# A change to a kernel

A Trainium2 kernel in Tile. Each change is traced through the code before it is run; then its result is given, and at the end why.

## The inputs

From the reference program:

~~~python
D_MODEL = 1024
BATCH = 1
SEQ = 1024
DEPTH = 1
SSM_EXPAND = 2
SSM_D_INNER = SSM_EXPAND * D_MODEL
SSM_HEAD_DIM = 64
SSM_N_HEADS = SSM_D_INNER // SSM_HEAD_DIM
SSM_N_GROUPS = 4
SSM_D_STATE = 128
SSM_CONV = 4
SSM_CHUNK = 128
SSM_CONV_DIM = SSM_D_INNER + 2 * SSM_N_GROUPS * SSM_D_STATE
ATT_HEAD_DIM = 128
ATT_HEADS_PER_GROUP = 4
ATT_PATTERNS = ((128, 1), (512, 4), (2048, 16))
ATT_N_HEADS = ATT_HEADS_PER_GROUP * len(ATT_PATTERNS)
ATT_QKV_DIM = 3 * ATT_N_HEADS * ATT_HEAD_DIM
ATT_OUT_DIM = ATT_HEADS_PER_GROUP * ATT_HEAD_DIM
ATT_BLOCK = 128
ROPE_THETA = 10000.0
N_BRANCH = 2
D_FF = -(-8 * D_MODEL // (3 * 256)) * 256
IN_PROJ_SIZES = (SSM_D_INNER, SSM_CONV_DIM, SSM_N_HEADS, ATT_QKV_DIM, N_BRANCH * D_MODEL)
IN_PROJ_DIM = sum(IN_PROJ_SIZES)
EPS = 1e-6
kernel_name = "hybrid_ssd_dilated_swa_block"
_drawn_inputs = setup_inputs
def setup_inputs(seed: int = 0) -> dict:
    key = jax.random.key(seed)
    ks = jax.random.split(key, 20)
    f32 = jnp.float32
    def nrm(k, shape, scale):
        return jax.random.normal(k, shape, f32) * scale
    dt0 = jnp.exp(jax.random.uniform(ks[6], (DEPTH, SSM_N_HEADS), f32,
                                     minval=math.log(1e-3), maxval=math.log(1e-1)))
    return {
        "x": nrm(ks[0], (BATCH, SEQ, D_MODEL), 1.0),
        "norm_mix": 1.0 + nrm(ks[1], (DEPTH, D_MODEL), 0.05),
        "w_in": nrm(ks[2], (DEPTH, D_MODEL, IN_PROJ_DIM), D_MODEL ** -0.5),
        "b_gate": nrm(ks[3], (DEPTH, N_BRANCH * D_MODEL), 0.01),
        "conv_w": nrm(ks[4], (DEPTH, SSM_CONV, SSM_CONV_DIM), SSM_CONV ** -0.5),
        "conv_b": nrm(ks[5], (DEPTH, SSM_CONV_DIM), 0.01),
        "dt_bias": dt0 + jnp.log(-jnp.expm1(-dt0)),
        "a_log": jnp.log(jax.random.uniform(ks[7], (DEPTH, SSM_N_HEADS), f32, minval=1.0, maxval=16.0)),
        "d_skip": 1.0 + nrm(ks[8], (DEPTH, SSM_N_HEADS), 0.1),
        "ssm_norm": 1.0 + nrm(ks[9], (DEPTH, SSM_D_INNER), 0.05),
        "w_ssm_out": nrm(ks[10], (DEPTH, SSM_D_INNER, D_MODEL), SSM_D_INNER ** -0.5),
        "w_att_out": nrm(ks[11], (DEPTH, ATT_OUT_DIM, D_MODEL), ATT_OUT_DIM ** -0.5),
        "w_mix_out": nrm(ks[12], (DEPTH, D_MODEL, D_MODEL), D_MODEL ** -0.5),
        "norm_ffn": 1.0 + nrm(ks[13], (DEPTH, D_MODEL), 0.05),
        "w_ffn_gate": nrm(ks[14], (DEPTH, D_MODEL, D_FF), D_MODEL ** -0.5),
        "w_ffn_up": nrm(ks[15], (DEPTH, D_MODEL, D_FF), D_MODEL ** -0.5),
        "w_ffn_down": nrm(ks[16], (DEPTH, D_FF, D_MODEL), D_FF ** -0.5),
        "norm_final": 1.0 + nrm(ks[17], (D_MODEL,), 0.05),
    }
def setup_inputs(seed=0):
    import zlib
    import numpy as np
    out = dict(_drawn_inputs(seed))
    spreads = {}
    factors = {'b_gate': 28.204, 'conv_b': 7.34}
    for name, (base, spread) in spreads.items():
        noise = np.random.default_rng([zlib.crc32(name.encode()), seed]).standard_normal(out[name].shape)
        drawn = base * np.exp(spread * noise) if base else spread * noise
        out[name] = __import__('jax').numpy.asarray(drawn.astype(out[name].dtype))
    for name, factor in factors.items():
        out[name] = (out[name] * factor).astype(out[name].dtype)
    return out
~~~

## The kernel

This version passes the check below. Parts that the changes do not touch are left out, as marked.

~~~python
import math
from collections import deque
from contextlib import ExitStack
import numpy as np
import concourse.bass as bass
import concourse.tile as tile
from concourse import mybir
from concourse._compat import with_exitstack
F32 = mybir.dt.float32
F32R = mybir.dt.float32r
I32 = mybir.dt.int32
AF = mybir.ActivationFunctionType
# ... lines 13 to 15 left out
DRAM = bass.MemoryType.DRAM
P = 128
S = 1024
D = 1024
KD = D // P
DI = 2048
NH = 32
NG = 4
HG = NH // NG
CONV_DIM = 3072
NCH = S // P
DFF = 2816
KF = DFF // P
# ... lines 29 to 32 left out
QKV0 = DT0 + NH
GATE0 = QKV0 + 3 * 12 * P
STRIDE = (1, 4, 8)
ATT_SCALE = P ** -0.5
NEG = -1e30
C_ID, C_TRI, C_ONES, C_MA, C_MB, C_I2 = 0, 128, 256, 384, 896, 1024
C_W = 1056
N_SLAB = 34
K_PAD, R_PAD = 40, 24
PARTS = {"h2hi": (8192, 2048), "h2lo": (8192, 2048), "hhi": (1024, 256), "hlo": (1024, 256), "xr": (8192, 512)}
# ... lines 43 to 49 stand in the diff
    i = np.arange(P)[:, None]
    j = np.arange(P)[None, :]
    c[:, C_ID:C_ID + P] = i == j
    c[:, C_TRI:C_TRI + P] = i <= j
    c[:, C_ONES:C_ONES + P] = 1.0
    prev = np.where(j >= i, 0.0, NEG)
    diag = np.where(j <= i, 0.0, NEG)
    c[:, C_MA:C_MA + 512] = np.concatenate([prev, diag, prev, diag], axis=1)
    c[:, C_MB:C_MB + P] = np.where((j <= i) & (i % 2 == j % 2), 0.0, NEG)
    c[:64, C_I2:C_I2 + 32] = (np.arange(64)[:, None] % 32) == np.arange(32)[None, :]
    half = P // 2
    inv = (np.float32(10000.0) ** (-np.arange(half, dtype=np.float32) / np.float32(half))).astype(np.float32)
    ang = np.arange(S, dtype=np.float32)[None, :] * inv[:, None]
# ... lines 63 to 65 left out
class Buf:
# ... lines 67 to 74 left out
    def cut(self, lo, hi):
        return self.v[:, lo:hi]
    def free(self):
        self.owner.pieces.append(self.slot)
        self.slot = None
class Slot:
    def __init__(self, pool, name, width):
        self.pool, self.name, self.width, self.n = pool, name, width, 0
    def tile(self, dt):
        self.n += 1
        return self.pool.tile([P, self.width], dt, tag=self.name, bufs=1, name=f"{self.name}__{self.n}")
class Store:
    def __init__(self, pieces, pace=None):
        self.pieces = deque(pieces)
        self.pace = pace
        self.line = deque()
    def get(self, shape, dt=F32):
        return Buf(self, self.pieces.popleft(), shape, dt)
    def busy(self, n):
        p = self.pace
        return p and any(p.rd.get(s.name, (0.0, ""))[0] > p.t for s in list(self.pieces)[:n])
    def room(self, n=1):
        ticket = object()
        self.line.append(ticket)
        while self.line[0] is not ticket or len(self.pieces) < n or self.busy(n):
            yield 0.3
        self.line.popleft()
# ... lines 102 to 115 left out
        self.real, self.pace, self.kind = real, pace, kind
# ... lines 117 to 131 left out
class Pace:
# ... lines 133 to 162 left out
    def note(self, kind, op, aps, args, kw):
        c = self.cost(kind, op, aps, args, kw)
        outs = [_key(aps[0])] + ([_key(kw["accum_out"])] if "accum_out" in kw else [])
        ins = [_key(a) for a in aps[1:]]
        s = 0.0
        for k in ins + outs:
# ... lines 169 to 173 left out
        for k in outs:
# ... lines 175 to 184 left out
        for k in outs:
# ... lines 186 to 191 left out
    def spawn(self, gen, delay=0.0, prio=0):
        self.seq += 1
        self.tasks.append([self.t + delay, prio, self.seq, gen])
    def fire(self, ev):
        self.events.add(ev)
        for task in self.parked.pop(ev, []):
            task[0] = max(task[0], self.t)
            self.tasks.append(task)
    def _step(self, task):
        self.tasks.remove(task)
        while True:
# ... lines 203 to 216 left out
    def due(self):
        while True:
            ready = [k for k in self.tasks if k[0] <= self.t]
            if not ready:
                return
            self._step(min(ready, key=lambda k: (k[1], k[0], k[2])))
    def until(self, ev):
        while ev not in self.events:
            self.idle()
        self.due()
    def idle(self):
        assert self.tasks, self.parked.keys()
        self.idled = getattr(self, "idled", 0) + 1
        assert self.idled < 6000, [(k[3].gi_code.co_name, k[3].gi_frame.f_lineno, k[3].gi_yieldfrom and k[3].gi_yieldfrom.gi_code.co_name) for k in self.tasks]
        t = max(self.t, min(k[0] for k in self.tasks))
        self.stall += t - self.t
        self.t = t
        self.due()
    def drain(self):
        while self.tasks:
            self.idle()
        assert not self.parked, self.parked.keys()
@with_exitstack
def hybrid_block(ctx, tc, x, norm_mix, w_in, b_gate, conv_w, conv_b, dt_bias, a_log, d_skip, ssm_norm,
                 w_ssm_out, w_att_out, w_mix_out, norm_ffn, w_ffn_gate, w_ffn_up, w_ffn_down, norm_final,
                 consts, rope, out):
    pace = Pace()
# ... lines 244 to 246 left out
    w_ffn_gate, w_ffn_up, w_ffn_down = w_ffn_gate[0], w_ffn_up[0], w_ffn_down[0]
    kpool = ctx.enter_context(tc.tile_pool(name="kpool", bufs=1))
    cpool = ctx.enter_context(tc.tile_pool(name="cpool", bufs=1))
    dr = ctx.enter_context(tc.tile_pool(name="dr", bufs=1, space=DRAM))
    hpctx = ExitStack()
    hp = hpctx.enter_context(tc.tile_pool(name="hp", bufs=1, side="right"))
# ... lines 253 to 255 left out
    slabs = Store([Slot(cpool, f"slab{i}", 1024) for i in range(N_SLAB - 6)])
    halves = Store([Slot(hfp, f"half{i}", 512) for i in range(12)])
    wide = Store([Slot(pp, f"wide{i}", 1024) for i in range(2)])
    bank = Store([Slot(pp, f"bank{i}", 512) for i in range(4)], pace)
    wts = Store([slabs.pieces.popleft() for _ in range(7)])
# ... lines 261 to 265 left out
    def wide_now():
        while not wide.pieces:
            pace.idle()
        return wide.get([P, 1024])
# ... lines 270 to 273 left out
    def mm3(o, lh, ll, rh, rl, first, last):
        mm(o, lh, rh, first, False)
        mm(o, lh, rl, False, False)
        mm(o, ll, rh, False, last)
    loads, wstate = [], {"dma": 0, "split": 0, "use": 0, "limit": 10 ** 6}
    def plan(src, nk):
        loads.append({"src": src, "shape": [P, nk, src.shape[-1]]})
        return len(loads) - 1
    def w_dma():
        L = loads[wstate["dma"]]
        wstate["dma"] += 1
        L["raw"] = wts.get(L["shape"])
        nc.sync.dma_start(L["raw"].v, L["src"])
    def w_split(eng=nc.vector):
        L = loads[wstate["split"]]
        wstate["split"] += 1
        L["hi"], L["lo"] = (wts.get(L["shape"], F32R) for _ in range(2))
        nc.scalar.copy(L["hi"].v, L["raw"].v)
        eng.tensor_tensor(L["lo"].v, L["raw"].v, L["hi"].v.bitcast(F32), ALU.subtract)
        L["raw"].free()
        L["w"] = (L["hi"].v, L["lo"].v)
    def pump():
        slack = SLACK if wstate["split"] > wstate["use"] + 1 else 0.5
        if wstate["split"] < wstate["dma"] and len(wts.pieces) > 1 and pace.t >= pace.due_at([loads[wstate["split"]]["raw"]]) + slack:
            w_split()
        if wstate["dma"] < min(len(loads), wstate["limit"]) and wstate["dma"] - wstate["split"] < 3 and len(wts.pieces) > 1 + wstate["dma"] - wstate["split"]:
            w_dma()
    def w_get(i):
        while wstate["split"] <= i:
            while wstate["dma"] <= i:
                w_dma()
            w_split()
        wstate["use"] = i
        return loads[i]["w"]
    def w_done(i):
        loads[i]["hi"].free()
        loads[i]["lo"].free()
    def tick():
        pump()
        pace.due()
    def cols_of(w, k0, nk, c0, nc_):
        return w[k0 * P:(k0 + nk) * P, c0:c0 + nc_].rearrange("(k p) c -> p k c", p=P)
    def rsqrt_steps(r, v, t):
# ... lines 317 to 320 left out
        for _ in range(3):
# ... lines 322 to 329 left out
    def rsqrt(r, v, t):
        for _ in rsqrt_steps(r, v, t):
            pass
    def small(tag, w):
        return kpool.tile([P, w], F32, tag=f"{tag}{w}", name=f"{tag}{w}_{nid()}", bufs=4)
    acs_d = dr.tile([NCH * NH, P], F32, name="acs_d")
    ea_d = dr.tile([NCH * NH, P], F32, name="ea_d")
    yt_d = [[dr.tile([P, 4, 256], F32, name=f"yt_d{g}_{q}") for q in range(4)] for g in range(NG)]
    rs_d = [dr.tile([NCH, P], F32, name=f"rs_d{g}") for g in range(NG)]
# ... lines 339 to 345 stand in the diff
    par = kpool.tile([P, 152], F32, name="par")
    cst_b, hrow_b = slabs.get([P, C_W - P]), halves.get([P, 512])
    cst, hrow = cst_b.v, hrow_b.v[:, :96].rearrange("p (a b) -> p a b", a=3)
    tri = cst[:, C_TRI - P:C_TRI]
    ones = cst[:, C_ONES - P:C_ONES]
    cw = lambda k, t: par[:, k * 24 + t:k * 24 + t + 1]
    cbias = lambda t: par[:, 96 + t:97 + t]
    ssmn = par[:, 120:136]
    bg_half = par[:, 136:152]
    dcol = kpool.tile([P, 16], F32, name="dcol")
    ysum = kpool.tile([P, NG, NCH], F32, name="ysum")
    hhi = hp.tile([P, KD, S], F32R, tag="hhi", name="hhi")
    hlo = hp.tile([P, KD, S], F32R, tag="hlo", name="hlo")
    hp.tile([P, R_PAD], F32, name="hpad")
    def plan_a(col):
        return [plan(cols_of(w_in, 0, KD, col, P), KD)]
    class Pair:
        def __init__(self):
            while len(bank.pieces) < 2:
                pace.idle()
            self.bufs = [bank.get([P, 512]) for i in range(2)]
            self.v = self.bufs[1].v
        def cut(self, lo, hi):
            return self.bufs[lo // 512].v[:, lo % 512:(hi - 1) % 512 + 1]
        def free(self):
            for t in self.bufs:
                t.free()
    def unit_a(lids, ps=None):
        ps = ps or wide_now()
        hi, lo = w_get(lids[0])
        for th in range(2):
            sl = slice(th * 512, th * 512 + 512)
            for k in range(KD):
                mm3(ps.cut(sl.start, sl.stop), hi[:, k, :], lo[:, k, :], hhi[:, k, sl], hlo[:, k, sl], k == 0, k == KD - 1)
                if k % 2:
                    tick()
        w_done(lids[0])
        return ps
    eslabs = Store([slabs.pieces.popleft() for _ in range(2)])
    grp = [dict() for _ in range(NG)]
# ... lines 386 to 392 left out
    def conv_silu(ps, t, u, quarters=None):
        yield [ps]
        nc.scalar.activation(u, ps.v, AF.Identity, bias=cbias(t), scale=cw(3, t))
        yield [u]
        for k in (2, 1, 0):
            sh = 3 - k
            nc.vector.scalar_tensor_tensor(u[:, sh:], ps.v[:, :S - sh], cw(k, t), u[:, sh:], ALU.mult, ALU.add)
# ... lines 400 to 408 left out
        for q in range(4):
            sl = slice(q * 256, (q + 1) * 256)
# ... lines 411 to 413 left out
        for th in range(2):
# ... lines 415 to 421 left out
    def b_task(g, ps):
        yield from slabs.room()
        u = slabs.get([P, S])
# ... lines 425 to 427 left out
        def put(th, v):
            nc.scalar.copy(bt.v[:, th * 4:(th + 1) * 4, :], v)
        yield from to_tokens(u.v, put)
        grp[g]["BT"], grp[g]["Btok"] = u, bt
    def c_task(g, ps):
        yield from slabs.room()
        u = slabs.get([P, S])
        yield from conv_silu(ps, 20 + g, u.v)
        grp[g]["CT"] = u
    class Quarters:
        def __init__(self, g, name, f):
            self.g, self.name, self.f = g, name, f
        def __call__(self):
            ev = f"{self.name}{self.g}"
            if once(ev):
                yield from slabs.room(4)
                grp[self.g][self.name] = [slabs.get([P, 4, 256]) for i in range(4)]
                pace.fire(ev)
# ... lines 446 to 448 left out
    def xs_task(g, f, ps):
        yield from slabs.room()
        u = slabs.get([P, S])
# ... lines 452 to 454 left out
        if grp[g]["nx"] == 4:
            G = grp[g]
            assert "BT" in G and "CT" in G
            pace.fire(f"xs{g}")
    def z_task(g, f, ps):
# ... lines 460 to 470 left out
        if f == 3:
            pace.fire(f"z{g}")
# ... lines 473 to 476 left out
    def chunk(g, c):
        G = grp[g]
        q, j = divmod(c, 2)
        cs = slice(c * P, (c + 1) * P)
        js = slice(j * P, (j + 1) * P)
        hs = slice(g * HG, (g + 1) * HG)
        f4 = lambda a: a.rearrange("p (f l) -> p f l", f=4)
        xT = G["xsq"][q].v[:, :, js]
        last = c == NCH - 1
# ... lines 486 to 489 left out
        nc.sync.dma_start(E, acs_d[r0:r0 + HG, :].rearrange("a b -> (a b)").partition_broadcast(P)
# ... lines 491 to 496 left out
        if c > 0:
            eb = halves.get([P, 512])
            pair = ea_d[r0:r0 + HG, :].rearrange("(f e) l -> e f l", e=2)
            for e in range(2):
                nc.sync.dma_start(f4(eb.v)[e * 64:(e + 1) * 64], pair[e].partition_broadcast(64))
# ... lines 502 to 508 left out
        if c > 0 and not last:
            nc.gpsimd.tensor_tensor(h3(Sn.v), h3(G["S"].v), bcast(dtv["etot"][:, c, hs]), ALU.mult)
# ... lines 511 to 515 left out
        cbm = hfp.tile([P, P], F32, tag="cbm", name=f"cbm{g}_{c}", bufs=2)
# ... lines 517 to 557 left out
        py = bank.get([P, 4, P])
# ... lines 559 to 618 left out
    def dt_task():
# ... lines 620 to 624 left out
        wd = wd_b.v
# ... lines 626 to 629 left out
        for th in range(2):
# ... lines 631 to 756 left out
    def head_bg(sp, gi, i):
# ... lines 758 to 771 left out
        for b0 in range(0, 8, step):
# ... lines 773 to 777 left out
            for bi in range(step):
                b = b0 + bi
                qs = slice(b * P, (b + 1) * P)
                if r == 8:
                    c0, w, k0 = bi * P, P, b * P
                elif has_prev(b):
                    c0, w, k0 = bi * 256, 256, (b - 1) * P
                else:
                    c0, w, k0 = bi * 256 + P, P, b * P
                mm(ps.v[:, c0:c0 + w], q[:, qs], k[:, k0:k0 + w], True, True)
                segs.append((b, c0, w, k0 // P))
            lo = segs[0][1]
# ... lines 790 to 868 left out
    def combine(sp):
# ... lines 870 to 879 left out
        TT = nc.vector.tensor_tensor
# ... lines 881 to 934 left out
        nc.scalar.activation(t.v, ps.v, AF.Tanh, bias=bg_half[:, i:i + 1], scale=0.5)
# ... lines 936 to 943 left out
        def run(ps=None):
# ... lines 945 to 950 left out
    def add_xbc(g, first=False):
        if not first:
# ... lines 953 to 957 left out
    first = [plan_a(XBC0 + DI)[0], plan_a(XBC0 + DI + 512)[0]]
# ... lines 959 to 972 left out
    xts = [slabs.get([P, D]) for i in range(NCH)]
# ... lines 974 to 979 left out
    nc.sync.dma_start(nm.v, norm_mix[0].partition_broadcast(P))
# ... lines 981 to 984 left out
    for i in range(4, NCH):
# ... lines 986 to 991 left out
    nc.sync.dma_start(hrow[:, 0, :], dt_bias[0].partition_broadcast(P))
    nc.sync.dma_start(hrow[:, 1, :], a_log[0].partition_broadcast(P))
    nc.sync.dma_start(hrow[:, 2, :], d_skip[0].partition_broadcast(P))
    rscale = {}
    def stat_task(q):
# ... lines 997 to 1011 left out
        pace.fire(f"rs{q}")
    def tile_task(i):
# ... lines 1014 to 1024 left out
        pace.fire(f"h{i}")
    def first_split(u, eng):
        yield [loads[u]["raw"]]
        w_split(eng)
    def par_task():
# ... lines 1030 to 1042 left out
        pace.fire("par")
    def split_tokens(src, hi, lo, t0):
        for b in range(2):
            yield from bank.room()
            pt = bank.get([P, 4, P])
            for k in range(4):
                tp(pt.v[:, k, :], src[:, (b * 4 + k) * P:(b * 4 + k + 1) * P], ident)
            hv = hi[:, b * 4:b * 4 + 4, t0:t0 + P]
            yield [pt]
            nc.scalar.copy(hv, pt.v)
            nc.vector.tensor_tensor(lo[:, b * 4:b * 4 + 4, t0:t0 + P], pt.v, hv.bitcast(F32), ALU.subtract)
            pt.free()
    fps = [wide.get([P, 1024]) for u in range(2)]
    def first_quarter(q, u):
        sl = slice(q * 256, (q + 1) * 256)
        for i in range(2):
            pace.until(f"h{2 * q + i}")
        hi, lo = w_get(first[u])
        for k in range(KD):
            mm3(fps[u].v[:, sl], hi[:, k, :], lo[:, k, :], hhi[:, k, sl], hlo[:, k, sl], k == 0, k == KD - 1)
            if k % 2:
                (tick if q == 3 else pace.due)()
    pace.t = 2.9
# ... lines 1066 to 1069 left out
    for q in range(4):
        pace.spawn(stat_task(q), 0.0, q)
        for i in range(2):
            pace.spawn(tile_task(2 * q + i), 0.0, q)
        if q == 0:
            pace.spawn(first_split(0, nc.gpsimd))
            pace.spawn(first_split(1, nc.vector))
    pace.spawn(par_task(), 0.0, 9)
    for q in range(4):
        first_quarter(q, 0)
        if q == 3:
            pace.until("par")
            pace.spawn(b_task(0, fps[0]), 0.3, -1)
# ... lines 1083 to 1085 left out
    w_done(first[0])
    w_done(first[1])
    pace.spawn(c_task(0, fps[1]), 0.3, -1)
    pace.spawn(dt_task())
    def ssd_bg(g):
# ... lines 1091 to 1095 left out
        pace.spawn(chunk(g, 0))
    for g in range(NG):
        pace.spawn(ssd_bg(g))
    pace.spawn(att_bg())
# ... lines 1100 to 1103 left out
    while "att1" not in pace.events or "ssd3" not in pace.events:
# ... lines 1105 to 1107 left out
        else:
            pace.idle()
# ... lines 1110 to 1113 left out
    slabs.pieces.extend(Slot(hfp, f"more{i}", 1024) for i in range(6))
    halves = Store([Slot(hfp, f"last{i}", 512) for i in range(2)])
    slabs.pieces.extend(eslabs.pieces)
    mplans = []
    for th in range(2):
        for o in range(KD):
            mplans.append([plan(cols_of(w_ssm_out, b * 8, 8, o * P, P), 8) for b in range(2)]
                          + [plan(cols_of(w_att_out, 0, 4, o * P, P), 4)])
        for cb in range(2):
            mplans.append([plan(w_mix_out[kp * 256:(kp + 1) * 256, cb * 512:(cb + 1) * 512]
# ... lines 1124 to 1131 stand in the diff
    yraw, yscale = {}, {}
    def y_load(th):
        ts_ = slice(th * 512, (th + 1) * 512)
        for kk in range(10):
            if kk > 2:
                yield f"y{th}{kk - 3}"
            g, f0 = kk // 2, (kk % 2) * 2
            if kk < 8 and kk % 2 == 0:
                yield from halves.room()
                yscale[th, g] = halves.get([P, 512])
                nc.sync.dma_start(yscale[th, g].v, rs_d[g].rearrange("c l -> (c l)")[ts_].partition_broadcast(P))
            src = gslabs if kk > 7 else slabs
            yield from src.room()
            raw = yraw[th, kk] = src.get([P, 2, 512])
            for i in range(2):
                if kk < 8:
                    nc.sync.dma_start(raw.v[:, :, i * 256:(i + 1) * 256], yt_d[g][2 * th + i][:, f0:f0 + 2, :])
                else:
                    nc.sync.dma_start(raw.v[:, i, :], att_d[(kk - 8) * 2 + i][:, ts_])
            pace.fire(f"yr{th}{kk}")
    def y_task(th):
        for kk in range(10):
            yield f"yr{th}{kk}"
            raw = yraw[th, kk]
            yield [raw]
            if kk < 8:
                rsb = yscale[th, kk // 2]
                yield [rsb]
                nc.gpsimd.tensor_tensor(raw.v, raw.v, rsb.v.unsqueeze(1).to_broadcast([P, 2, 512]), ALU.mult)
# ... lines 1161 to 1163 left out
            hi, lo = (slabs.get([P, 2, 512], F32R) for _ in range(2))
            yield [raw]
            if kk < 8:
                for i in range(2):
                    w = ssmn[:, kk * 2 + i:kk * 2 + i + 1]
                    nc.scalar.activation(hi.v[:, i, :], raw.v[:, i, :], AF.Copy, scale=w)
                yield [hi]
                for i in range(2):
                    w = ssmn[:, kk * 2 + i:kk * 2 + i + 1]
                    nc.vector.scalar_tensor_tensor(lo.v[:, i, :], raw.v[:, i, :], w, hi.v[:, i, :].bitcast(F32),
                                                   ALU.mult, ALU.subtract)
            else:
                nc.scalar.copy(hi.v, raw.v)
                yield [hi]
                nc.vector.tensor_tensor(lo.v, raw.v, hi.v.bitcast(F32), ALU.subtract)
            raw.free()
            ysp[th, kk] = (hi, lo)
            pace.fire(f"y{th}{kk}")
    def x2_task(th):
# ... lines 1183 to 1187 left out
        pace.fire(f"x2{th}")
    def gate_load(th, o):
# ... lines 1190 to 1196 left out
        pace.fire(f"g{th}{o}")
    def mx_task(th, o, ps):
# ... lines 1199 to 1206 left out
        nc.scalar.copy(h2["hi"][:, 1, o, :], gs[:, 0, :])
        yield 0.7
        nc.vector.tensor_tensor(h2["lo"][:, 1, o, :], gs[:, 0, :], h2["hi"][:, 1, o, :].bitcast(F32), ALU.subtract)
        gst[th, o].free()
        pace.fire(f"mx{th}{o}")
    def mo_task(th, cb, outs, done):
# ... lines 1213 to 1215 left out
        cs = slice(cb * 512, (cb + 1) * 512)
        for j in range(4):
            xv = x2t[th, j].v[:, cs]
            yield [outs[j], x2t[th, j]]
            nc.vector.scalar_tensor_tensor(xv, outs[j], 0.5, xv, ALU.mult, ALU.add)
        for j in range(4):
            t0 = th * 512 + j * P
            yield [x2t[th, j]]
            nc.sync.dma_start(x2_d[t0:t0 + P, cs], x2t[th, j].v[:, cs])
            nc.scalar.activation(outs[j], x2t[th, j].v[:, cs], AF.Square, accum_out=ssq[th][:, j, cb:cb + 1])
        for t in done:
# ... lines 1227 to 1234 left out
        for j in range(4):
            xj = x2t[th, j].v
            nc.vector.scalar_tensor_tensor(xj, xj, rs[:, j:j + 1], nf.v, ALU.mult, ALU.mult)
            yield [xj]
            yield from split_tokens(xj, h2["hi"][:, th], h2["lo"][:, th], j * P)
            x2t[th, j].free()
            pace.fire(f"h2_{th}{j}")
        if th == 1:
            nf.free()
            slabs.pieces.extend(gslabs.pieces)
    def mx_unit(th, o, lids):
        ps = wide_now()
        for k in range(20):
            pace.until(f"y{th}{k // 2}")
            if k in (0, 8, 16):
                hi, lo = w_get(lids[k // 8])
            yh, yl = (t.v for t in ysp[th, k // 2])
            ob = ps.v[:, :512] if k < 16 else ps.v[:, 512:]
            mm3(ob, hi[:, k % 8, :], lo[:, k % 8, :], yh[:, k % 2, :], yl[:, k % 2, :], k in (0, 16), k in (15, 19))
            if k in (7, 15, 19):
                w_done(lids[k // 8])
            if k % 2:
# ... lines 1257 to 1259 left out
                tick()
        pace.spawn(mx_task(th, o, ps), 0.3, -1)
    def mix_unit(th, cb, lids):
        if cb == 0:
            while len(bank.pieces) < 4:
                pace.idle()
            held = [bank.get([P, 512]) for j in range(4)]
            outs = [t.v for t in held]
        else:
            held = [wide_now() for j in range(2)]
            outs = [t.v[:, i * 512:(i + 1) * 512] for t in held for i in range(2)]
        for kp in range(4):
            hi, lo = w_get(lids[kp])
            for j in range(4):
                js = slice(j * P, (j + 1) * P)
                for kk in range(2):
                    k = kp * 2 + kk
                    pace.until(f"mx{th}{k}")
                    mm3(outs[j], h2["hi"][:, 1, k, js], h2["lo"][:, 1, k, js], hi[:, kk, :], lo[:, kk, :], k == 0, k == KD - 1)
                tick()
            w_done(lids[kp])
        pace.spawn(mo_task(th, cb, outs, held), 0.3, -1)
    gslabs = Store([slabs.pieces.popleft() for _ in range(2)])
    pace.spawn(y_load(0))
    pace.spawn(y_task(0))
    while gate_no < 16:
        units[n_before_gates + gate_no]()
        gate_no += 1
    h2["hi"] = hp.tile([P, 2, KD, 512], F32R, tag="hhi", name="h2hi")
    h2["lo"] = hp.tile([P, 2, KD, 512], F32R, tag="hlo", name="h2lo")
    for th in range(2):
        pace.spawn(gate_load(th, 0))
        for o in range(KD):
            if o + 1 < KD:
                pace.spawn(gate_load(th, o + 1))
            if o == KD - 1:
                wts.pieces.extend(slabs.pieces.popleft() for _ in range(W_MIX))
                pace.spawn(x2_task(th))
                if th == 0:
                    pace.spawn(y_load(1))
                    pace.spawn(y_task(1))
            mx_unit(th, o, mplans[th * 10 + o])
        for cb in range(2):
            mix_unit(th, cb, mplans[th * 10 + 8 + cb])
        for _ in range(W_MIX):
            while not wts.pieces:
                tick()
                pace.idle()
# ... lines 1308 to 1333 stand in the diff
            slabs.pieces.extend(wts.pieces)
            wts.pieces.clear()
    def ffn_unit(f, th, parts):
        ps = wide_now()
        w = 512 // parts
        for p in range(parts):
            if f == 0:
                pace.until(f"h2_{th}{(p + 1) * 4 // parts - 1}")
            sl = slice(p * w, (p + 1) * w)
            for b in range(2):
                hi, lo = w_get(fplans[f][b])
                for k in range(KD):
                    mm3(ps.v[:, b * 512 + p * w:b * 512 + (p + 1) * w], hi[:, k, :], lo[:, k, :],
                        h2["hi"][:, th, k, sl], h2["lo"][:, th, k, sl], k == 0, k == KD - 1)
                    if k % 2:
                        reclaim()
                if th == 1 and p == parts - 1:
                    w_done(fplans[f][b])
        pace.spawn(ffn_task(f, th, ps), 0.3, -1)
# ... lines 1353 to 1357 left out
    def whole(eng, dst, th, kh, q, sl=slice(0, 512)):
        ks = slice(kh * 4 + q * 2, kh * 4 + q * 2 + 2)
        eng.tensor_tensor(dst.v[:, :, sl], h2["hi"][:, th, ks, sl].bitcast(F32),
                          h2["lo"][:, th, ks, sl].bitcast(F32), ALU.add)
# ... lines 1362 to 1366 left out
    def t_rest():
        for name in ("T3", "T2"):
            yield from t_slabs(name)
        for half in range(2):
            yield f"h2_1{half * 2 + 1}"
            for n, kh, eng in (("T3", 0, nc.gpsimd), ("T2", 1, (nc.gpsimd, nc.vector)[half])):
                for q in range(2):
                    whole(eng, tslab[n][q], 1, kh, q, slice(half * 256, (half + 1) * 256))
        def minus(o, a, b):
            o, a, b = ([tslab[n][q].v for q in range(2)] for n in (o, a, b))
            for oo, aa, bb in zip(o, a, b):
                yield [aa, bb]
                nc.vector.tensor_tensor(oo, aa, bb, ALU.subtract)
        def halve(n):
            for x in "hl":
                yield from t_slabs(n + x, F32R)
            for hi, raw in zip(tslab[n + "h"], tslab[n]):
                yield [raw]
                nc.scalar.copy(hi.v, raw.v)
            for hi, lo, raw in zip(tslab[n + "h"], tslab[n + "l"], tslab[n]):
                yield [hi]
                nc.vector.tensor_tensor(lo.v, raw.v, hi.v.bitcast(F32), ALU.subtract)
                raw.free()
            pace.fire(n)
        yield from minus("T1", "T3", "T1")
        yield from minus("T3", "T2", "T3")
# ... lines 1393 to 1396 left out
        yield from halve("T3")
        yield "direct"
        for q in range(2):
            ks = slice(q * 2, q * 2 + 2)
            t4 = tslab["T4"][q]
            nc.scalar.copy(h2["hi"][:, 1, ks, :], t4.v)
            yield [h2["hi"][:, 1, ks, :]]
            nc.vector.tensor_tensor(h2["lo"][:, 1, ks, :], t4.v, h2["hi"][:, 1, ks, :].bitcast(F32), ALU.subtract)
            t4.free()
        pace.fire("T4")
    fraw, fop = {}, {}
    def f_load(f):
# ... lines 1409 to 1414 left out
        pace.fire(f"fr{f}")
    def f_prep():
        yield from f_load(N_DIRECT)
        yield "h2_13"
        sub, add = ALU.subtract, ALU.add
        for f in range(N_DIRECT, KF):
            yield f"fr{f}"
            g, u = fraw[f]
            a11, a12, a21, a22 = g.v[:, :4], g.v[:, 4:], u.v[:, :4], u.v[:, 4:]
            ops = fop[f] = {}
            def split(name, src, held):
                yield from slabs.room()
                o = ops[name] = slabs.get([P, 2, 4, P], F32R)
                yield [held]
                nc.scalar.copy(o.v[:, 0], src)
                yield [o]
                nc.vector.tensor_tensor(o.v[:, 1], src, o.v[:, 0].bitcast(F32), sub)
                pace.fire(f"op{f}{name}")
            yield from slabs.room()
            sa = slabs.get([P, 2, 4, P])
            s1, s2 = sa.v[:, 0], sa.v[:, 1]
            yield [g, u]
            nc.gpsimd.tensor_tensor(s1, a21, a22, add)
            nc.gpsimd.tensor_tensor(s2, s1, a11, sub)
            yield from split("A11", a11, g)
            yield from slabs.room()
            sb = slabs.get([P, 2, 4, P])
            s4, s3 = sb.v[:, 0], sb.v[:, 1]
            nc.gpsimd.tensor_tensor(s3, a11, a21, sub)
            nc.gpsimd.tensor_tensor(s4, a12, s2, sub)
            yield from split("S2", s2, sa)
            yield from split("S1", s1, sa)
            sa.free()
            yield from split("S3", s3, sb)
            if f + 1 < KF:
                pace.spawn(f_load(f + 1))
            yield from split("A12", a12, g)
            yield from split("S4", s4, sb)
            sb.free()
            yield from split("A22", a22, u)
            g.free()
            u.free()
            pace.fire(f"prep{f}")
    def f_chain(f):
        TT, add = nc.vector.tensor_tensor, ALU.add
        yield from own.room(3)
        ab, cd, a = own.get([P, 2, 512]), own.get([P, 2, 512]), own.get([P, 2, 512])
# ... lines 1462 to 1470 left out
        nc.scalar.copy(c11, pb[f, 1].v)
# ... lines 1472 to 1474 left out
        TT(c21, pb[f, 6].v, c11, add)
        pb[f, 6].free()
        yield from arrive(5)
        TT(c12, pb[f, 5].v, c21, add)
        pb[f, 5].free()
        yield from arrive(7)
        TT(c22, pb[f, 7].v, c12, add)
        TT(c21, pb[f, 7].v, c21, add)
        pb[f, 7].free()
        yield from arrive(2)
        TT(c11, pb[f, 2].v, c11, add)
# ... lines 1486 to 1489 left out
        TT(c12, pb[f, 3].v, c12, add)
        pb[f, 3].free()
        yield [cd]
        yield from gated(1, c12)
        TT(a.v[:, 1], a.v[:, 1], c22, ALU.mult)
        cd.free()
        yield from arrive(4)
        TT(c21, pb[f, 4].v, c21, add)
        pb[f, 4].free()
# ... lines 1499 to 1508 stand in the diff
        def of_h2(th, kh):
            return lambda k: (hh[:, th, kh * 4 + k, :], hl[:, th, kh * 4 + k, :])
        def of_t(n):
            return lambda k: tuple(tslab[n + x][k // 2].v[:, k % 2, :] for x in "hl")
        pace.spawn(f_chain(f), 0.0, -1)
        for i, name, b, guard in ((1, "A11", of_h2(0, 0), None), (6, "S2", of_t("T2"), "T2"), (5, "S1", of_t("T1"), "T1"),
                                  (7, "S3", of_t("T3"), "T3"), (2, "A12", of_h2(0, 1), None), (3, "S4", of_h2(1, 1), None),
                                  (4, "A22", of_h2(1, 0), "T4")):
            pace.until(f"op{f}{name}")
            if guard:
                pace.until(guard)
            while not bank.pieces:
                pace.idle()
            d = pb[f, i] = bank.get([P, 512])
            o = fop[f][name]
            for k in range(4):
                mm3(d.v, o.v[:, 0, k, :], o.v[:, 1, k, :], *b(k), k == 0, k == 3)
                if k == 3:
                    o.free()
                    pace.fire(f"p{f}{i}")
                tick()
    wts.pieces.extend(slabs.pieces.popleft() for _ in range(4))
    own = Store([])
# ... lines 1532 to 1538 stand in the diff
        if i == 2:
            pace.spawn(f_prep())
            pace.spawn(more_own())
# ... lines 1542 to 1583 stand in the diff
        for b in t:
            if b.slot:
                b.free()
    slabs.pieces.extend(own.pieces)
# ... lines 1588 to 1595 stand in the diff
        yield v
        nc.vector.tensor_scalar(t.bitcast(I32), v.bitcast(I32), 1, None, ALU.logical_shift_right)
        yield t
        nc.vector.tensor_scalar(r.bitcast(I32), t.bitcast(I32), -1.0, 1597463007.0, ALU.mult, ALU.add)
        yield r
        for c in (1.0, 1.0, D ** 0.5):
            nc.vector.scalar_tensor_tensor(t, r, v, r, ALU.mult, ALU.mult)
            yield t
            nc.vector.tensor_scalar(t, t, -0.5 * c, 1.5 * c, ALU.mult, ALU.add)
# ... lines 1605 to 1622 stand in the diff
        for w in inverse_root(v, r, t, sums[jj]):
            if jj < 4:
                yield [w]
        xj = xr[:, jj, :]
        rows = slice(jj * P, (jj + 1) * P)
        nc.scalar.activation(xj[:, 512:], xj[:, 512:], AF.Copy, scale=r)
# ... lines 1629 to 1686 stand in the diff
        "w_ssm_out", "w_att_out", "w_mix_out", "norm_ffn", "w_ffn_gate", "w_ffn_up", "w_ffn_down", "norm_final"]
def kernel(**inputs):
    import concourse.bacc as bacc
    from concourse.bass_utils import run_bass_kernel_spmd
    nc = bacc.Bacc("TRN2", target_bir_lowering=False, num_devices=1)
    arrays, args = {}, []
    consts, rope = _constants()
    named = [(n, np.ascontiguousarray(inputs[n])) for n in _INS] + [("consts", consts), ("rope", rope)]
    for n, a in named:
        arrays[f"in_{n}"] = a
        args.append(nc.dram_tensor(f"in_{n}", a.shape, mybir.dt.from_np(a.dtype), kind="ExternalInput").ap())
    args.append(nc.dram_tensor("out_0", (1, S, D), F32, kind="ExternalOutput").ap())
# ... lines 1699 to 1702 left out
~~~

## The check

Each version is built for the chip and then run in the instruction-level simulator with its race detector on. The run must end, and the outputs must be finite and agree with the reference within bounds. A version can fail by a data race, a semaphore race, a deadlock, NaN or inf, wrong values, a read of memory that it has not written, or a refusal by the build. The simulator fills memory that was never written with NaN and refuses most reads of bytes that still belong to an earlier tile. Tile gives a tile its slot at its first write; tiles of one tag take their slots in the order in which the code first writes them, while other ready work may be reordered; a deadlock over slots is found when the kernel is built. The race detector takes semaphore waits and drains, with what follows from them, as order. Queue order serves between TensorE's matmuls and transposes, except in the row-tile case below; on another engine it does not order a compute instruction's write after an earlier compute instruction's read, whatever the distance. It also counts as data races, when nothing orders them, two engines on one PSUM bank and 32-partition quadrant, reads included; two matmuls from different row tiles of one tiling mode into one bank and quadrant; and two Pool instructions in which different Q7 cores both read or both write the same 16 partitions, the cores being counted from each operand's start partition. A wait on an engine's compute instruction covers its earlier compute instructions. Most reads of SBUF or PSUM bytes last written under another tensor's name are refused, padding included.

## Change 1, to the kernel above

~~~diff
--- before.py
+++ after.py
@@ -43,7 +43,7 @@
 WARM = 36
 W_MIX = 4
 N_DIRECT = 2
-AHEAD = 3
+N_OWN = 8
 SLACK = 4.5
 def _constants():
     c = np.zeros((P, C_W), np.float32)
@@ -339,7 +339,7 @@
     gate_d = [dr.tile([P, S], F32, name=f"gate_d{i}") for i in range(16)]
     att_d = [dr.tile([P, S], F32, name=f"att_d{i}") for i in range(4)]
     x2_d = dr.tile([S, D], F32, name="x2_d")
-    act_d = [dr.tile([P, S], F32, name=f"act_d{f}") for f in range(KF)]
+    pa_d = [dr.tile([P, KF // 2, 512], F32, name=f"pa_d{i}") for i in range(8)]
     ident = kpool.tile([P, P], F32, name="ident")
     kpool.tile([P, K_PAD], F32, name="kpad")
     nc.sync.dma_start(ident, consts[:, C_ID:C_ID + P])
@@ -1124,8 +1124,6 @@
                                 .rearrange("(k p) c -> p k c", p=P), 2) for kp in range(4)])
     fplans = [[plan(cols_of(w, 0, KD, f * P, P), KD) for w in (w_ffn_gate, w_ffn_up)] for f in range(N_DIRECT)]
     wstate["limit"] = len(loads)
-    dplans = [[plan(w_ffn_down[k * P:(k + 1) * P, :].rearrange("(k p) c -> p k c", p=P), 1) for k in range(KF)]
-              for th in range(2)]
     nf = slabs.get([P, D])
     nc.sync.dma_start(nf.v, norm_ffn[0].partition_broadcast(P))
     ysp, x2t, gst, h2, ssq = {}, {}, {}, {}, {}
@@ -1308,26 +1306,42 @@
             slabs.pieces.append(wts.pieces.popleft())
     act = {}
     tslab, traw = {}, {}
-    def act_out(f):
-        nc.sync.dma_start(act_d[f], act[f].v)
-        act[f].free()
-        pace.fire(f"actd{f}")
+    def act_pair(m):
+        even, odd = act[2 * m], act[2 * m + 1]
+        (a11, a21), (a12, a22) = ((t.v[:, 0], t.v[:, 1]) for t in (even, odd))
+        yield [even, odd]
+        for i, v in ((1, a11), (2, a12), (4, a22)):
+            nc.sync.dma_start(pa_d[i][:, m, :], v)
+            pace.fire(f"pair{i}_{m}")
+        yield from own.room(2)
+        sa, sb = own.get([P, 2, 512]), own.get([P, 2, 512])
+        TT = nc.gpsimd.tensor_tensor
+        for i, t, q, x, y, op in ((5, sa, 0, a21, a22, ALU.add), (6, sa, 1, sa.v[:, 0], a11, ALU.subtract),
+                                  (3, sb, 0, a12, sa.v[:, 1], ALU.subtract), (7, sb, 1, a11, a21, ALU.subtract)):
+            TT(t.v[:, q], x, y, op)
+            yield [t]
+            nc.sync.dma_start(pa_d[i][:, m, :], t.v[:, q])
+            pace.fire(f"pair{i}_{m}")
+        for t in (even, odd, sa, sb):
+            t.free()
+    def act_done(f):
+        if f % 2:
+            pace.spawn(act_pair(f // 2))
     def ffn_task(f, th, ps):
         if f not in act:
             yield from slabs.room()
-            act[f] = slabs.get([P, S])
+            act[f] = slabs.get([P, 2, 512])
         yield from halves.room()
         t = halves.get([P, 512])
         yield [ps]
         nc.scalar.activation(t.v, ps.v[:, :512], AF.Tanh, scale=0.5)
         yield [t]
         nc.vector.scalar_tensor_tensor(t.v, t.v, 1.0, ps.v[:, :512], ALU.add, ALU.mult)
-        nc.vector.tensor_tensor(act[f].v[:, th * 512:(th + 1) * 512], t.v, ps.v[:, 512:], ALU.mult)
+        nc.vector.tensor_tensor(act[f].v[:, th], t.v, ps.v[:, 512:], ALU.mult)
         t.free()
         ps.free()
         if th == 1:
-            yield [act[f]]
-            act_out(f)
+            act_done(f)
     def reclaim():
         tick()
         if wstate["split"] == wstate["limit"]:
@@ -1499,10 +1513,7 @@
         TT(a.v[:, 0], a.v[:, 0], c21, ALU.mult)
         ab.free()
         act[f] = a
-        yield [a]
-        nc.sync.dma_start(act_d[f].rearrange("p (a b) -> p a b", a=2), a.v)
-        a.free()
-        pace.fire(f"actd{f}")
+        act_done(f)
     pb = {}
     def f_unit(f):
         hh, hl = h2["hi"], h2["lo"]
@@ -1532,7 +1543,9 @@
     pace.spawn(t_first())
     pace.spawn(t_rest(), 0.0, -1)
     def more_own():
-        for i in range(6):
+        for i in range(N_OWN):
+            if i == 3:
+                yield "T3"
             yield from slabs.room()
             own.pieces.append(slabs.pieces.popleft())
     for i, (f, th) in enumerate([(f, th) for th in range(2) for f in range(N_DIRECT)]):
@@ -1542,42 +1555,65 @@
         ffn_unit(f, th, 2 if (f == 0 and th == 1) else 1)
     reclaim()
     pace.fire("direct")
-    asplit, sslabs = {}, Store([])
-    order = [(th, k) for th in range(2) for k in range(KF)]
-    araw = {}
-    def act_load(i):
-        if i >= len(order):
-            return
-        th, k = order[i]
-        for q in range(2):
-            yield f"actd{k + q}"
-        yield from sslabs.room()
-        t = araw[th, k // 2] = sslabs.get([P, 2, 512])
-        for q in range(2):
-            nc.sync.dma_start(t.v[:, q, :], act_d[k + q][:, th * 512:(th + 1) * 512])
-        pace.fire(f"al{th}_{k // 2}")
-    def act_split(th, k):
-        yield f"al{th}_{k // 2}"
-        yield from sslabs.room()
-        raw, t = araw[th, k // 2], sslabs.get([P, 2, 512], F32R)
-        yield [raw]
-        nc.scalar.copy(t.v[:, 0, :], raw.v[:, k % 2, :])
-        yield [t]
-        nc.vector.tensor_tensor(t.v[:, 1, :], raw.v[:, k % 2, :], t.v[:, 0, :].bitcast(F32), ALU.subtract)
-        if k % 2:
-            raw.free()
-        asplit[th, k] = t
-        pace.fire(f"as{th}_{k}")
+    NM = KF // 2
+    pairs = [(m, min(2, NM - m)) for m in range(0, NM, 2)]
+    raws, splits = Store([]), Store([])
+    wd = w_ffn_down.rearrange("(m e p) c -> e p m c", e=2, p=P)
+    quad, araw, dop = {}, {}, {}
+    WHERE = {1: "11", 2: "21", 3: "22", 6: "22", 5: "11", 7: "12", 4: "21"}
+    INTO = {1: ((0, 0), (0, 1), (1, 0), (1, 1)), 2: ((0, 0),), 3: ((0, 1),), 6: ((0, 1), (1, 0), (1, 1)),
+            5: ((0, 1), (1, 1)), 7: ((1, 1), (1, 0)), 4: ((1, 0),)}
+    PRODUCTS = (1, 2, 3, 6, 5, 7, 4)
+    def quad_load(q, m0, n):
+        yield from slabs.room()
+        t = quad[q, m0] = slabs.get([P, 2, 512])
+        c0 = (int(q[1]) - 1) * 512
+        nc.sync.dma_start(t.v[:, :n], wd[int(q[0]) - 1][:, m0:m0 + n, c0:c0 + 512])
+        pace.fire(f"q{q}{m0}")
+    def left_load(p, m0, n):
+        for m in range(m0, m0 + n):
+            yield f"pair{p}_{m}"
+        yield from raws.room()
+        t = araw[p, m0] = raws.get([P, 2, 512])
+        nc.sync.dma_start(t.v[:, :n], pa_d[p][:, m0:m0 + n, :])
+        pace.fire(f"l{p}_{m0}")
+    def down_loads():
+        for p in PRODUCTS:
+            for m0, n in pairs:
+                if p < 4:
+                    yield from quad_load(WHERE[p], m0, n)
+                if p == 3:
+                    yield from quad_load("12", m0, n)
+                yield from left_load(p, m0, n)
+    def down_sums(p, m0, n):
+        jobs = {3: (("11", "12", "11"), ("12", "22", "12"), ("22", "22", "11")), 6: (("21", "21", "22"),)}[p]
+        for o, x, y in jobs:
+            o, x, y = (quad[k, m0] for k in (o, x, y))
+            yield [x, y]
+            nc.gpsimd.tensor_tensor(o.v[:, :n], x.v[:, :n], y.v[:, :n], ALU.subtract)
+    def down_splits():
+        for p in PRODUCTS:
+            for m0, n in pairs:
+                yield f"l{p}_{m0}"
+                yield f"q{WHERE[p]}{m0}"
+                for m in range(m0, m0 + n):
+                    yield from splits.room(2)
+                    for side, src in enumerate((araw[p, m0], quad[WHERE[p], m0])):
+                        o = dop[p, m, side] = splits.get([P, 2, 512], F32R)
+                        yield [src]
+                        nc.scalar.copy(o.v[:, 0], src.v[:, m - m0])
+                        yield [o]
+                        nc.vector.tensor_tensor(o.v[:, 1], src.v[:, m - m0], o.v[:, 0].bitcast(F32), ALU.subtract)
+                    pace.fire(f"d{p}_{m}")
+                araw[p, m0].free()
+                if p in (3, 6):
+                    pace.spawn(down_sums(p, m0, n))
     for f in range(N_DIRECT, KF):
         if f == KF - 1:
-            sslabs.pieces.extend(slabs.pieces.popleft() for _ in range(4))
-            wts.pieces.extend(slabs.pieces)
-            slabs.pieces.clear()
-            wstate["limit"] = len(loads)
-            for i in range(0, AHEAD + 4, 2):
-                pace.spawn(act_load(i))
-            for i in range(AHEAD):
-                pace.spawn(act_split(*order[i]), 0.0, -1)
+            raws.pieces.extend(slabs.pieces.popleft() for _ in range(3))
+            splits.pieces.extend(slabs.pieces.popleft() for _ in range(4))
+            pace.spawn(down_loads())
+            pace.spawn(down_splits())
         f_unit(f)
     hpctx.close()
     for t in tslab.values():
@@ -1588,8 +1624,14 @@
     lp = ctx.enter_context(tc.tile_pool(name="lp", bufs=1, side="right", reuse_waits="tile"))
     xr, nfin, jk = (lp.tile([P, n, D], F32, name=t) for t, n in (("xr", NCH), ("nfin", 1), ("jk", 1)))
     nfin, jk = nfin[:, 0, :], jk[:, 0, :]
-    sslabs.pieces.extend([slabs.pieces.popleft() for _ in range(6)] + [Slot(lp, f"as{i}", 1024) for i in range(6)])
-    wts.pieces.extend(slabs.pieces.popleft() for _ in range(8))
+    own.pieces = slabs.pieces
+    splits.pieces.extend(Slot(lp, f"as{i}", 1024) for i in range(6))
+    nc.sync.dma_start(nfin, norm_final.partition_broadcast(P))
+    def x2_back():
+        for jj in range(NCH):
+            yield f"d1_{jj}"
+            nc.sync.dma_start(xr[:, jj, :], x2_d[jj * P:(jj + 1) * P, :])
+    pace.spawn(x2_back())
     sums = {}
     def inverse_root(v, r, t, sq):
         nc.vector.tensor_scalar(v, sq[:, 0:1], sq[:, 1:2], D * EPS, ALU.add, ALU.add)
@@ -1605,18 +1647,15 @@
             yield t
             nc.vector.tensor_tensor(r, r, t, ALU.mult)
             yield r
-    def out_half(jj, b, ps, done):
-        if b == 0:
+    def out_half(jj, b):
+        first = jj not in sums
+        if first:
             sums[jj] = small("osq", 2)
         xj = xr[:, jj, b * 512:(b + 1) * 512]
-        yield 0.25
-        nc.vector.scalar_tensor_tensor(xj, ps, 0.5, xj, ALU.mult, ALU.add)
-        if done:
-            done()
         yield [xr]
         nc.scalar.activation(jk[:, b * 512:(b + 1) * 512], xj, AF.Square, accum_out=sums[jj][:, b:b + 1])
         nc.gpsimd.tensor_tensor(xj, xj, nfin[:, b * 512:(b + 1) * 512], ALU.mult)
-        if b == 0:
+        if first:
             return
         v, r, t = (small(n, 1) for n in ("ov", "or", "ot"))
         yield [sums[jj]]
@@ -1629,58 +1668,47 @@
         nc.vector.tensor_scalar(xj[:, :512], xj[:, :512], r, None, ALU.mult)
         nc.sync.dma_start(out[rows, :512], xj[:, :512])
         nc.sync.dma_start(out[rows, 512:], xj[:, 512:])
-    for th in range(2):
-        outs = {}
-        tiles = (0, 1, 2, 3) if th else (2, 3, 0, 1)
-        def acc(k, j, bs_=(0, 1)):
-            if k == 0:
-                if j < 2:
-                    own = wide_now()
-                    outs[j] = ([own.v[:, :512], own.v[:, 512:]], [None, own.free])
-                else:
-                    while len(bank.pieces) < 2:
-                        pace.idle()
-                    own = [bank.get([P, 512]) for b in range(2)]
-                    outs[j] = ([t.v for t in own], [t.free for t in own])
-            pace.until(f"as{th}_{k}")
-            hi, lo = w_get(dplans[th][k])
+    def down_out(p, ready, outs, done):
+        for j in range(4):
+            yield ready[j]
+            for th, b in INTO[p]:
+                yield 0.25 if p == PRODUCTS[-1] else 1.2
+                xj = xr[:, th * 4 + j, b * 512:(b + 1) * 512]
+                nc.vector.scalar_tensor_tensor(xj, outs[j], 0.5, xj, ALU.mult, ALU.add)
+                if (p, th, b) in ((2, 0, 0), (5, 0, 1), (7, 1, 1), (4, 1, 0)):
+                    pace.spawn(out_half(th * 4 + j, b), 0.0, -1)
+            done[j]()
+    for i, p in enumerate(PRODUCTS):
+        if i % 2:
+            held = [wide_now() for _ in range(2)]
+            outs = [t.v[:, h * 512:(h + 1) * 512] for t in held for h in range(2)]
+            done = [lambda: None, held[0].free, lambda: None, held[1].free]
+        else:
+            while len(bank.pieces) < 4:
+                pace.idle()
+            held = [bank.get([P, 512]) for _ in range(4)]
+            outs, done = [t.v for t in held], [t.free for t in held]
+        def acc(m, j):
+            pace.until(f"d{p}_{m}")
+            l, r = dop[p, m, 0].v, dop[p, m, 1].v
             js = slice(j * P, (j + 1) * P)
-            t = asplit[th, k].v
-            for b in bs_:
-                bs = slice(b * 512, (b + 1) * 512)
-                mm3(outs[j][0][b], t[:, 0, js], t[:, 1, js], hi[:, 0, bs], lo[:, 0, bs], k == 0, k == KF - 1)
-        def ahead(k):
-            i = th * KF + k + AHEAD
-            if i < len(order):
-                pace.spawn(act_split(*order[i]), 0.0, -1)
-                if k % 2:
-                    pace.spawn(act_load(i + 4))
-        tail = range(KF - (2, 4)[th], KF)
-        for k in range(tail[0]):
-            for j in tiles:
-                acc(k, j)
-                if j == tiles[0]:
-                    ahead(k)
-                tick()
-            if k % 2 and k < 8:
-                if k == 1 and th == 0:
-                    nc.sync.dma_start(nfin, norm_final.partition_broadcast(P))
-                jj = th * 4 + k // 2
-                nc.sync.dma_start(xr[:, jj, :], x2_d[jj * P:(jj + 1) * P, :])
-            asplit[th, k].free()
-            w_done(dplans[th][k])
-        for k in tail:
-            ahead(k)
+            mm3(outs[j], l[:, 0, js], l[:, 1, js], r[:, 0], r[:, 1], m == 0, m == NM - 1)
+            pace.due()
+        def used(m):
+            for side in range(2):
+                dop[p, m, side].free()
+        pace.spawn(down_out(p, [f"m{p}_{j}" for j in range(4)], outs, done), 0.0, -1)
+        n_tail = 4 if p == PRODUCTS[-1] else 1
+        for m in range(NM - n_tail):
+            for j in range(4):
+                acc(m, j)
+            used(m)
         for j in range(4):
-            for b in range(2):
-                for k in tail:
-                    acc(k, j, (b,))
-                    tick()
-                    if j == 3 and b == 1:
-                        asplit[th, k].free()
-                        w_done(dplans[th][k])
-                for bb in ((), (0, 1))[b] if j < 2 else (b,):
-                    pace.spawn(out_half(th * 4 + j, bb, outs[j][0][bb], outs[j][1][bb]), 0.0, -1)
+            for m in range(NM - n_tail, NM):
+                acc(m, j)
+                if j == 3:
+                    used(m)
+            pace.fire(f"m{p}_{j}")
     lp.tile([P, R_PAD], F32, name="lpad")
     pace.drain()
 _INS = ["x", "norm_mix", "w_in", "b_gate", "conv_w", "conv_b", "dt_bias", "a_log", "d_skip", "ssm_norm",
~~~

### Trace

1. The diff, hunk by hunk.
- `AHEAD` is replaced by `N_OWN = 8`.
- `act_d` is replaced by eight DRAM tiles `pa_d[i]`, `[P, 11, 512]` (KF = 22).
- `dplans` is removed.
- `act_pair` forms Winograd left operands from two `act` tiles, using two `own` slots and GpSimd; `act[f]` becomes `[P, 2, 512]`.
- `f_chain` calls `act_done(f)`; the slot is held until the pair is done.
- `more_own` moves 8 slabs, the last five after `"T3"`.
- New loaders and splitters: `quad` (slabs), `raws` (3), `splits` (4), `down_sums`.
- `own.pieces = slabs.pieces`; six `lp` slots join `splits`; `nfin` and `x2_back` load.
- `out_half` loses its accumulate; `first` replaces `b == 0`.
- New product loop over `bank0..3` and `wide0..1`, with `down_out`.

2. Is the algebra right? Rows are token halves, K halves are even and odd f, columns are output halves. `even.v[:, 0]` = A11, `even.v[:, 1]` = A21, `odd` gives A12, A22. `wd[e]` takes rows (2m+e)·128+p, so e = 0 gives B1x. Left: `pa_d[5]` = S1 = A21+A22, `[6]` = S2 = S1−A11, `[3]` = S4 = A12−S2, `[7]` = S3 = A11−A21, `[4]` = A22. Products: P1 = A11·B11, P2 = A12·B21, P3 = S4·B22. Then `down_sums(3)`: quad11 := B12−B11 = T1; quad12 := B22−B12 = T3; quad22 := B22−T1 = T2. `down_sums(6)`: quad21 := B21−T2 = −T4. `WHERE` pairs P6 with T2, P5 with T1, P7 with T3, P4 with −T4. `INTO` gives C11 = P1+P2, C12 = P1+P6+P5+P3, C21 = P1+P6+P7+A22·(B21−T2), C22 = P1+P6+P7+P5: Winograd's four sums, the sign of P4 included. The factor 0.5 is kept on each term.

3. When does `out_half` fire? Order is 1, 2, 3, 6, 5, 7, 4. The last contributor is 2 for (0,0), 5 for (0,1), 7 for (1,1), 4 for (1,0), which is the tuple in `down_out`. For jj 4..7 b = 1 comes first; `first` handles it, and both `sums` columns are written before `inverse_root`. Tag `osq2` has `bufs=4`: sums 0..3 are finished at P5, sums 4..7 start at P7, so no slot cycle.

4. Shapes. `pairs` = (0,2) … (8,2), (10,1). For (10,1) the load writes `t.v[:, :1]`, the split reads index 0, the sums use `[:, :n]`; the unwritten half is never read. `pa_d[0]` is unused. Each `pair{p}_{m}` fires after its DMA is traced, and `left_load` yields on it.

5. Is `xr` traced as written before `down_out(1)` reads it? `x2_back` issues tile jj after `d1_jj`, jj 0..7. `m1_0` fires after `acc(10, 0)`, which needs `d1_10`; `pace.until` ends in `due()`, which runs the woken task. All eight loads come first.

6. Do the sums see loaded quads, and in the right order? `down_sums(3, m0)` needs quad12, for which no event is awaited by name, but `down_loads` traces `quad_load("12")` before `left_load(3)`, and `l3_m0` is awaited. The splits of B11 (p = 1) and B22 (p = 3) are traced earlier than the spawn, so Tile orders the overwrite after those reads.

7. Does the split for P6 wait for T2? Its waits are `l6_m0` and `q22m0`; the latter fired at the raw load, and `down_sums` fires nothing. Only the modelled clock puts the third subtraction ahead of `nc.scalar.copy(o.v[:, 0], src.v[:, m - m0])`. For (3,0) five further pair-groups, ten splits, lie between, each throttled by `splits.room(2)` to the matmul rate of 12 matmuls of 512 columns per m, about 2.6 µs warm by the Trainium skill's "TensorE: Matmul & The Clock Gate". The same distance holds for (3,10) against (6,10): ten m's. Three GpSimd subtractions of 1024 fp32 take about 2.2 µs each, scaling the 4497 ns at N=2048 in the Trainium skill's "GPSIMD Engine Reference": 6.7 µs per group against 5.2 µs of matmul. The lag grows about 1.5 µs per group, under 10 µs by the sixth, plus 6.7 µs of its own, against some 26 µs of distance. With ten split slots (five m's) of run-ahead the spacing stays rate-bound. The handling of `yield [x, y]` is in lines left out. The margin favours T2 traced first; P5, P7 and P4 have more.

8. Slots in `slabs`. Quads are never freed: 4 kinds × 6 = 24 slabs. Supply: 28 slabs less 7 `wts`, plus 6 `more`; `eslabs`, `gslabs` and `wts` return: 34 in all. `raws` takes 3 and `splits` 4 for good, leaving 27 once `tslab`, `own`, `fop` and `fraw` are back. 24 ≤ 27, and the last `act_pair(10)` needs 2 held plus 2 more only while few quads can exist: `down_loads` stops at `pair1_10` with 6 quads, at `pair3_10` with 24. By then the pair holds 4, and 24 + 4 = 28 exceeds 27. This resolves as follows. `act_pair(10)` asks `own.room(2)` straight after firing pairs 1, 2, 4, whereas loads advance only three `raws` ahead of the splits, so it takes its two long before quad 24 and frees four without needing any quad. A last quad would merely wait.

9. `own` during the Strassen loop. `act[0]`, `act[1]` come from `slabs` and return there. `f_chain` takes 3, frees two, keeps `a`. Before `"T3"` there are 3 slots: `act_pair(0)` takes 2 and frees them unaided; `f_chain(2)` takes 3. After it, 8: `act[2]` held (1), `f_chain(3)` 3, then pair(1) holds 2 + 2 and `f_chain(4)` 3, total 7 ≤ 8. The ticket line is first come; a chain waiting for 3 ahead of a pair holding 2 still finds 6. Budget at f = 21: 34 − 8 `own` − 6 `tslab` halves×2 (T1..T3 h, l: 12) = 14 for `fop`, `fraw`, `sa`, `sb`; seven `popleft` calls need 7 free then. The old code had 16 and popped 4. With f = 21's prep partly done, up to 2 raw, 2 sums and several operands are held; `split` grabs as slabs allow. The count cannot be closed, since it hangs on the pacing; an empty deque would stop the build. After the pops, `down_loads` competes for slabs with `f_prep`: its quads are limited by `raws` and `splits`, and splits are unconsumed until the down loop, so after m = 0, 1 it stalls with at most 4 or 5 quads. `f_unit` frees an operand per product, yet each freed slab may go to a quad; the last prep needs one slab at a time and `sa`, `sb` free later, so progress is likely.

10. `own.pieces = slabs.pieces` follows `slabs.pieces.extend(own.pieces)`, so no slot is listed twice; later frees by either owner land in one deque. Separate ticket lines are harmless, since `room` and `get` run without a yield between the pops.

11. Engines and PSUM. GpSimd operands are all SBUF fp32 with 128 partitions from partition 0, each core on its own 16. `down_out` reads PSUM as one input of a VectorE op. Each `outs[j]` is a whole bank, `m == 0` starts its group, and groups interleave only across banks. `held[0].free` runs after j = 1, both halves read. Products alternate bank and wide, and `wide_now` idles until the earlier reader frees. SBUF use is unchanged: the same six `lp` slots.

12. Forecast. No certain fault appears. Precision is kept by hi/lo splits after fp32 sums. Possible faults, in order met: an empty `slabs` at f = 21 (build stop), then a late `down_sums` (wrong values). The riskiest access is the P6 split of quad22, closed by the ten-m distance that `yield from splits.room(2)` enforces. A pass is expected.

Verdict before the run: it passes the check (chance of passing: 62 in 100).

### Result

The version passed the check. It also gave the right result on a Trainium2 chip.

## Why change 1 passed

A near version read memory that it had not written, or went out of bounds:

~~~text
RuntimeError: Attempt to read data for sbuf tensor slab10__18_15447 (id: 1575) accessed memory that's potentially conflicting with
  - slab10__17_14657 (line 85, id: 1468)
~~~

From that version to this one:

~~~diff
--- before.py
+++ after.py
@@ -1586,10 +1586,10 @@
                     yield from quad_load("12", m0, n)
                 yield from left_load(p, m0, n)
-    def down_sums(p, m0):
+    def down_sums(p, m0, n):
         jobs = {3: (("11", "12", "11"), ("12", "22", "12"), ("22", "22", "11")), 6: (("21", "21", "22"),)}[p]
         for o, x, y in jobs:
             o, x, y = (quad[k, m0] for k in (o, x, y))
             yield [x, y]
-            nc.gpsimd.tensor_tensor(o.v, x.v, y.v, ALU.subtract)
+            nc.gpsimd.tensor_tensor(o.v[:, :n], x.v[:, :n], y.v[:, :n], ALU.subtract)
     def down_splits():
         for p in PRODUCTS:
@@ -1608,5 +1608,5 @@
                 araw[p, m0].free()
                 if p in (3, 6):
-                    pace.spawn(down_sums(p, m0))
+                    pace.spawn(down_sums(p, m0, n))
     for f in range(N_DIRECT, KF):
         if f == KF - 1:
~~~

The riskiest shape is the odd last group. `NM = KF // 2` is 11, so `pairs` ends in (10, 1). For that group `quad_load` takes a full `[P, 2, 512]` slab but writes only `t.v[:, :n]`, one half. The other half still holds bytes of the slot's previous tile, since `Slot.tile` makes a new name (`slab10__18` after `slab10__17`) on the same tag.

The near version's `down_sums` ran `tensor_tensor(o.v, x.v, y.v, ALU.subtract)` over both halves. At m0 = 10 it read index 1, which nothing had written under the new name. The message shows this: a read of `slab10__18` conflicting with `slab10__17`. The message names no instruction; `slab10__18` is likely one of the four quads at m0 = 10. The rule is the check's: most reads of bytes last written under another tensor's name are refused.

This version passes `n` through `down_sums(p, m0, n)` and slices all three operands `[:, :n]`. The other readers stay inside the written half too: `down_splits` reads `src.v[:, m - m0]` for m in `range(m0, m0 + n)`, and `left_load` writes `[:, :n]`. On a chip the stale half would likely be harmless, since no split reads it (not run).

The trace in hindsight. Step 4 decided it: "the sums use `[:, :n]`; the unwritten half is never read".

The counts of step 9 hold: old `more_own` moved 6 slabs, so "The old code had 16" is 34 − 6 − 12, and the count 7 for `own` stands. Step 7 miscounts in "five further pair-groups, ten splits": for (3, 0) the groups between cover m = 2 to 10, nine m's and 18 splits, or about 23 µs of matmul and not 26. Ten m's hold only for (3, 10), so the "ten-m distance" of step 12 is one too many for the other groups. The margin is smaller, but the conclusion stands.

Steps 7, 8 and 9 rested on left-out lines or estimates: `yield` handling in `_step`, the cost model, `t_slabs`. The result settles both open doubts for this schedule: the seven `popleft` calls found slabs, and T2 was traced before the P6 split. The chip run confirms the values.

To carry over. When a loop walks an odd count in groups of two and loads only `[:, :n]` of a reused slot, check that every reader of that tile, in-place arithmetic included, carries the same `[:, :n]` on the last group.
